# A change to a kernel

A Trainium2 kernel in Tile. Each change is traced through the code before it is run; then its result is given, and at the end why.

## The inputs

From the reference program:

~~~python
D_MODEL = 1024
BATCH = 1
SEQ = 1024
DEPTH = 1
CHUNK = 64
N_META = 16
META_PAD = CHUNK - N_META
A_HEADS = 6
A_DK = 64
A_DV = 64
A_WIDTH = A_HEADS * A_DV
B_HEADS = 6
B_HEADDIM = 64
B_WIDTH = B_HEADS * B_HEADDIM
B_GROUPS = 2
B_DSTATE = 128
B_CONV = 4
B_CONV_DIM = B_WIDTH + 2 * B_GROUPS * B_DSTATE
C_GROUPS = 16
C_GROUP_CH = 16
C_WIDTH = C_GROUPS * C_GROUP_CH
C_STATE = 64
D_MIX = A_WIDTH + B_WIDTH + C_WIDTH
D_FF = 4 * D_MODEL
SPLITS = (A_WIDTH, A_WIDTH, A_WIDTH, A_WIDTH, B_WIDTH, B_CONV_DIM, B_HEADS, C_WIDTH)
D_IN = sum(SPLITS)
ALPHA = (2 * DEPTH) ** 0.25
BETA = (8 * DEPTH) ** -0.25
LN_EPS = 1e-5
RMS_EPS = 1e-6
S5_MAX_RE = -1e-4
kernel_name = 'hybrid_hgrn2_ssd_s5_deepnorm'
_first_inputs = setup_inputs
_narrow_inputs = setup_inputs
~~~

The reference program's inputs, by name, type and shape:

~~~text
x: float32 [1, 1024, 1024]
meta_tokens: float32 [16, 1024]
w_in: float32 [1, 1024, 3078]
hgrn_lb_logits: float32 [1, 384]
hgrn_norm_w: float32 [1, 64]
m2_conv_w: float32 [1, 4, 896]
m2_conv_b: float32 [1, 896]
m2_dt_bias: float32 [1, 6]
m2_a_log: float32 [1, 6]
m2_d: float32 [1, 6]
m2_norm_w: float32 [1, 384]
s5_a_re: float32 [1, 16, 64]
s5_a_im: float32 [1, 16, 64]
s5_log_dt: float32 [1, 16]
s5_b_re: float32 [1, 16, 64, 16]
s5_b_im: float32 [1, 16, 64, 16]
s5_c_re: float32 [1, 16, 16, 64]
s5_c_im: float32 [1, 16, 16, 64]
s5_d: float32 [1, 256]
s5_glu_w: float32 [1, 256, 256]
s5_glu_b: float32 [1, 256]
w_out: float32 [1, 1024, 1024]
ln1_g: float32 [1, 1024]
ln1_b: float32 [1, 1024]
w_mlp_in: float32 [1, 1024, 4096]
w_mlp_out: float32 [1, 4096, 1024]
ln2_g: float32 [1, 1024]
ln2_b: float32 [1, 1024]
~~~

## The kernel

This version passes the check below. Parts that the changes do not touch are left out, as marked.

~~~python
from contextlib import ExitStack
import concourse.bass as bass
import concourse.tile as tile
from concourse import mybir
from concourse._compat import with_exitstack
F32 = mybir.dt.float32
F32R = mybir.dt.float32r
I32 = mybir.dt.int32
AF = mybir.ActivationFunctionType
ALU = mybir.AluOpType
AX = mybir.AxisListType
PSUM = bass.MemoryType.PSUM
DRAM = bass.MemoryType.DRAM
D = 1024
SEQ = 1024
META = 16
T = SEQ + META
KD = D // 128
DFF = 4096
# ... lines 20 to 23 left out
NCH = SEQ // 128
SL = 8
SJ = T // SL
# ... lines 27 to 43 left out
    for _ in range(3):
# ... lines 45 to 52 left out
def tile_trunk(ctx, tc, xT, x_tok, w_vdt, w_ch, w_out, w_mi, w_mo, glu_w, pack, kconst,
               ln_gb, out, dbg=None):
    nc = tc.nc
    V, S, G, PE = nc.vector, nc.scalar, nc.gpsimd, nc.tensor
    dbg = dbg or {}
    def dump(name, ap):
        if name in dbg:
            nc.sync.dma_start(out=dbg[name], in_=ap)
    def tt(e, out, a, b, op):
        e.tensor_tensor(out=out, in0=a, in1=b, op=op)
    def mul(e, out, a, b):
        e.tensor_tensor(out=out, in0=a, in1=b, op=ALU.mult)
    def add(e, out, a, b):
        e.tensor_tensor(out=out, in0=a, in1=b, op=ALU.add)
# ... lines 67 to 69 left out
        V.scalar_tensor_tensor(out=out, in0=a, scalar=s, in1=b, op0=op0, op1=op1)
# ... lines 71 to 75 left out
    def split(hi, lo, src, ehi="act"):
        if ehi == "act":
            S.copy(hi, src)
        else:
            V.tensor_copy(hi, src)
        sub(V, lo, src, hi.bitcast(F32))
    def mm3(out, wh, wl, xh, xl, start, stop):
        PE.matmul(out, wh, xh, start=start, stop=False)
        PE.matmul(out, wh, xl, start=False, stop=False)
        PE.matmul(out, wl, xh, start=False, stop=stop)
    const = ctx.enter_context(tc.tile_pool(name="const", bufs=1))
    small = ctx.enter_context(tc.tile_pool(name="small", bufs=2))
    dram = ctx.enter_context(tc.tile_pool(name="dram", bufs=1, space=DRAM))
    pk = const.tile([128, NPACK], F32, name="pk")
    kc = const.tile([128, 834], F32, name="kc")
    def pc(name, *dims):
        o, w = POFF[name]
        a = pk[:, o:o + w]
        if dims:
            a = a.rearrange("p (a b) -> p a b", a=dims[0])
        return a
    ident = kc[:, 0:128]
    tri_le = kc[:, 128:256]
# ... lines 99 to 103 left out
    def rsqrt(out, x, n):
# ... lines 105 to 108 left out
        ts(V, i.bitcast(I32), x.bitcast(I32), 1, op0=ALU.logical_shift_right)
        ts(V, out.bitcast(I32), i.bitcast(I32), -1.0, float(0x5F3759DF), ALU.mult, ALU.add)
        ts(V, h, x, -0.5)
        for _ in range(3):
# ... lines 113 to 115 left out
    def load_h(src):
        raw = wpool.tile([128, 512], F32, tag="raw", name="raw", bufs=4)
        nc.sync.dma_start(out=raw, in_=src)
        hi = wpool.tile([128, 512], F32R, tag="hi", name="hi")
        lo = wpool.tile([128, 512], F32R, tag="lo", name="lo")
        split(hi, lo, raw)
        return hi, lo
    def load_w(src):
        return [load_h(src[:, 512 * j:512 * j + 512]) for j in range(2)]
    def kslices(w):
        return [[p.rearrange("p (k m) -> p k m", k=4)[:, k] for p in h] for h in w for k in range(4)]
    wctx = ExitStack()
    wpool = wctx.enter_context(tc.tile_pool(name="w", bufs=4))
    xs_ctx = ExitStack()
    xpool = xs_ctx.enter_context(tc.tile_pool(name="x", bufs=1))
    xh = xpool.tile([128, KD, T], F32R, name="xh")
# ... lines 132 to 146 stand in the diff
    wvl = wv.tile([128, KD, 390], F32R, name="wvl")
    ps0 = st0.enter_context(tc.tile_pool(name="ps0", bufs=8, space=PSUM))
    pv = {t: ps0.tile([128, 512], F32, tag="pv", name="pv") for t in range(1, 9)}
    for k in range(KD):
        wr = wv.tile([128, 390], F32, tag="wvr", name="wvr", bufs=2)
        nc.sync.dma_start(out=wr, in_=w_vdt[:, k, :])
        xr = wv.tile([128, T], F32, tag="xr", name="xr", bufs=2)
# ... lines 154 to 157 left out
        split(wvh[:, k], wvl[:, k], wr)
        split(xh[:, k], xl[:, k], xr)
        for t in range(1, 9):
            c0, n = tok(t)
            mm3(pv[t][:, 0:390], xh[:, k, c0:c0 + n], xl[:, k, c0:c0 + n],
                wvh[:, k], wvl[:, k], k == 0, k == KD - 1)
    for t in range(1, 9):
        S.copy(vt[t], pv[t][:, 0:384])
        V.tensor_copy(mb_small[:, t, :], pv[t][:, 384:390])
    p0 = ps0.tile([128, 512], F32, tag="pv", name="pv")
    for k in range(KD):
        mm3(p0[0:META, 0:390], xh[:, k, 0:META], xl[:, k, 0:META], wvh[:, k], wvl[:, k],
            k == 0, k == KD - 1)
# ... lines 171 to 176 stand in the diff
        return psG.tile([128, 512], F32, tag="g", name="pg")
    def pm(tag, bufs):
        return psM.tile([128, 512], F32, tag=tag, name="pm_" + tag, bufs=bufs)
# ... lines 180 to 185 left out
    def gemm_ch(j, blocks, evac):
        w = kslices(load_w(w_ch[j]))
        for c0, n in blocks:
            ps = pg()
            for k in range(KD):
                mm3(ps[:, :n], w[k][0], w[k][1], xh[:, k, c0:c0 + n], xl[:, k, c0:c0 + n],
                    k == 0, k == KD - 1)
            evac(ps[:, :n], c0, n)
    u_d = dram.tile([2, 128, SL, SJ], F32, name="u_d")
    y_d = dram.tile([2, 128, SL, SJ], F32, name="y_d")
    mixA_d = dram.tile([128, 3, SEQ], F32, name="mixA_d")
    mixC_d = dram.tile([128, 2, SEQ], F32, name="mixC_d")
    def exp_small(out, x):
        k = spool.tile([128, 8], F32, name="ex_k", tag="ex_k")
        r = spool.tile([128, 8], F32, name="ex_r", tag="ex_r")
# ... lines 201 to 208 left out
        ts(V, out, out, 1.0, op0=ALU.add)
# ... lines 210 to 212 left out
    def s5_params():
        n8 = lambda nm: spool.tile([128, 8], F32, name=nm)
        are, aim, ldt = pc("are"), pc("aim"), pc("ldt")
        lre, dt, xr, ang = n8("lre"), n8("s5dt"), n8("xr5"), n8("ang")
        mag, th, om, em1 = n8("mag"), n8("th5"), n8("om5"), n8("em1")
        kq, r, s2, sn, cm1, cs = n8("kq"), n8("r5"), n8("s2"), n8("sn"), n8("cm1"), n8("cs")
        lr, li, nr, den, sre, sim, t0 = n8("lr"), n8("li"), n8("nr"), n8("den"), n8("sre"), n8("sim"), n8("t05")
        ts(V, lre, are, S5_MAX_RE, op0=ALU.min)
# ... lines 221 to 224 left out
        S.activation(out=th, in_=xr, func=AF.Tanh, scale=0.5)
# ... lines 226 to 235 left out
        S.activation(out=s2, in_=r, func=AF.Sin, scale=0.5)
        S.activation(out=sn, in_=r, func=AF.Sin)
        stt(cm1, s2, -2.0, s2, ALU.mult, ALU.mult)
        ts(V, cs, cm1, 1.0, op0=ALU.add)
# ... lines 240 to 270 left out
    def bc(a, shape, axes):
        for ax in axes:
            a = a.unsqueeze(ax)
        return a.to_broadcast(shape)
    S5T = {}
    def s5_small():
        cs, sn, mag, lr, li, sre, sim = s5_params()
        tmp = [spool.tile([128, 128], F32, name=f"cts{i}") for i in range(2)]
        sh = [128, 8, 16]
# ... lines 280 to 306 left out
    def s5_tables(ct):
        i4 = slice(4 * ct, 4 * ct + 4)
        tg = [spool.tile([128, 576], F32, tag=f"ctg{i}", name=f"ctg{i}") for i in range(2)]
        er = spool.tile([128, 4, SJ + 1], F32, tag="er", name="er")
        ei = spool.tile([128, 4, SJ + 1], F32, tag="ei", name="ei")
# ... lines 312 to 316 left out
        while m < SJ:
            n = min(m, SJ - m)
            shp = [128, 4, n]
            cmul(V, er[:, :, m + 1:m + n + 1], ei[:, :, m + 1:m + n + 1], er[:, :, 1:n + 1], ei[:, :, 1:n + 1],
                 er[:, :, m:m + 1].to_broadcast(shp), ei[:, :, m:m + 1].to_broadcast(shp), [4, n], tg)
# ... lines 322 to 324 left out
        wt = spool.tile([128, 2, 4, 8, 16], F32, tag="bufA", name="wt")
        cmul(V, wt[:, 0], wt[:, 1], bc(S5T["bbr"][:, i4], sh4, [2]), bc(S5T["bbi"][:, i4], sh4, [2]),
             bc(pwr[:, :, 0:8], sh4, [3]), bc(pwi[:, :, 0:8], sh4, [3]), [4, 8, 16], tg)
        sh5 = [128, 4, 9, 16]
        cpr = spool.tile(sh5, F32, tag="cpr", name="cpr")
        cpn = spool.tile(sh5, F32, tag="cpn", name="cpn")
        cre, cim, ncr = pc("cre", 8)[:, i4], pc("cim", 8)[:, i4], S5T["ncr"][:, i4]
        cmul(V, cpr, None, bc(cre, sh5, [2]), bc(cim, sh5, [2]), bc(pwr, sh5, [3]), bc(pwi, sh5, [3]), [4, 9, 16], tg)
        cmul(V, cpn, None, bc(ncr, sh5, [2]), bc(cim, sh5, [2]), bc(pwi, sh5, [3]), bc(pwr, sh5, [3]), [4, 9, 16], tg)
        return dict(er=er, ei=ei, cpr=cpr, cpn=cpn, wt=wt)
    def s5_weights(ct, K):
        wt, cpr, cpn = K["wt"], K["cpr"], K["cpn"]
        W = spool.tile([128, 4, 2, 128], F32, tag="W5", name="W5")
        for i2 in range(2):
            ps = p_tr()
            for a in range(2):
                for ri in range(2):
                    o = (a * 2 + ri) * 128
                    PE.transpose(ps[:, o:o + 128], wt[:, ri, 2 * i2 + a].rearrange("p s c -> p (s c)"), ident)
            S.copy(W[:, 2 * i2:2 * i2 + 2].rearrange("p a r n -> p (a r n)"), ps)
        Tz = spool.tile([128, 8, 128], F32, tag="Tz", name="Tz")
        for g2 in range(2):
            KS = spool.tile([16, 4, 240], F32, tag="bufC", name="KS")
            V.memset(KS[:, :, 0:112], 0.0)
            ps = p_o()
            q0 = 64 * g2
            for i in range(4):
                for n, (l, r) in enumerate(((S5T["bbr"], cpr), (S5T["bbi"], cpn))):
                    PE.matmul(ps[0:16, i * 128:(i + 1) * 128], l[q0:q0 + 64, 4 * ct + i, :],
                              r[q0:q0 + 64, i, 0:8, :].rearrange("p s c -> p (s c)"),
# ... lines 355 to 369 stand in the diff
        ta = spool.tile([128, 2, 4, SJ], F32, tag="bufA", name="ta5")
        tb = spool.tile([128, 2, 4, SJ], F32, tag="bufC", name="tb5")
        for i in range(4):
            ps = p_sc()
            for ri in range(2):
                for g2 in range(2):
                    PE.matmul(ps[64 * g2:64 * g2 + 64, ri * SJ:(ri + 1) * SJ],
                              W[:, i, ri, 64 * g2:64 * g2 + 64], U[:, 2 * i + g2, :],
                              start=True, stop=True, skip_group_check=True)
            v = ps[:, 0:2 * SJ].rearrange("p (r j) -> p r j", r=2)
            sh = [128, 2, SJ]
            mul(V, ta[:, :, i], v, bc(er[:, i, 1:SJ + 1], sh, [1]))
            mul(V, tb[:, :, i], v, bc(ei[:, i, 1:SJ + 1], sh, [1]))
# ... lines 383 to 385 left out
        for ri in range(2):
            for i in range(4):
                V.tensor_tensor_scan(out=z[:, ri, i], data0=S5T["rho"][:, 4 * ct + i:4 * ct + i + 1].to_broadcast([128, SJ]),
# ... lines 389 to 392 left out
        tg = [spool.tile([128, 576], F32, tag=f"ctg{i}", name=f"ctg{i}") for i in range(2)]
        cmul(V, X[:, 0, :, 1:SJ], X[:, 1, :, 1:SJ], z[:, 0, :, 0:n], z[:, 1, :, 0:n],
             er[:, :, 1:SJ], ei[:, :, 1:SJ], [4, n], tg)
        Y = spool.tile([128, 8, SJ], F32, tag="bufC", name="Y5")
        for gs in ((0, 2, 4), (1, 3, 5), (6,), (7,)):
            ps = p_o()
            for a, g in enumerate(gs):
                i, q0 = g // 2, 64 * (g % 2)
                o = ps[:, a * SJ:(a + 1) * SJ]
                PE.matmul(o, K["Tz"][:, g, :], U[:, g, :], start=True, stop=False, skip_group_check=True)
                for ri, nm in enumerate(("cpr", "cpn")):
                    PE.matmul(o, K[nm][q0:q0 + 64, i, 1:9, :].rearrange("p s c -> p (s c)"),
                              X[q0:q0 + 64, ri, i, :], start=False, stop=(ri == 1), skip_group_check=True)
# ... lines 406 to 416 stand in the diff
        ts(V, p, p, 0.044715, 1.0, ALU.mult, ALU.add)
        mul(V, p, p, y)
        S.activation(out=p, in_=p, func=AF.Tanh, scale=GELU_C)
        stt(y, p, 1.0, y, ALU.add, ALU.mult)
# ... lines 421 to 427 stand in the diff
                ps = p_o()
                js = slice(2 + 64 * tb, 2 + 64 * tb + 64)
                pv_ = ps.rearrange("p (t j) -> p t j", t=SL)
                for ci in range(2):
                    PE.matmul(pv_, gw[:, ci, 128 * co:128 * co + 128], g2[ci][:, :, js],
                              start=(ci == 0), stop=(ci == 1))
                sg = sp2.tile([128, 512], F32, tag="glus", name="glus")
# ... lines 435 to 441 stand in the diff
            S.copy(dst[:, c0:c0 + n], ps)
        return f
    def ev_u(uch):
        def f(ps, c0, n):
# ... lines 446 to 452 stand in the diff
    for ct in range(2):
        uch = sp2.tile([128, SL, SJ], F32, tag="uch", name="uch")
        gemm_ch(ct, TB3, ev_u(uch))
        if ct == 0:
            s5_weights(0, K5)
            U = s5_in(0, uch)
            y0 = lambda: s5_half(0, K5, U)
    gemm_ch(2, TB3, ev_to(zf[:, 0]))
    g2 = [y0()]
    gemm_ch(3, TB3, ev_to(zf[:, 1]))
    K5 = s5_tables(1)
    s5_weights(1, K5)
    U = s5_in(1, uch)
    gemm_ch(4, TB3, ev_to(zf[:, 2]))
    g2.append(s5_half(1, K5, U))
    for ct in range(3):
        gemm_ch(5 + ct, TB2, ev_to(qr[:, ct]))
    s5_glu(g2)
# ... lines 471 to 477 stand in the diff
        lbl = pc("lbl")
        mx = const.tile([128, 3], F32, name="lbmx")
        ex = const.tile([128, 3], F32, name="lbex")
# ... lines 481 to 483 left out
        S.activation(out=ex, in_=ex, func=AF.Exp)
# ... lines 485 to 489 left out
    St = hw.tile([128, 3, 64], F32, name="St")
    HB = []
    for i in range(2):
        hb = dict(A=hw.tile([128, 3, 2, 128], F32, name=f"A{i}"), B=hw.tile([128, 3, 128], F32, name=f"B{i}"),
                  QK=hw.tile([128, 3, 128], F32, name=f"QK{i}"), P=hw.tile([128, 6, 128], F32, name=f"P{i}"),
                  F={h: hw.tile([128, 3, 128 // h], F32, name=f"F{h}_{i}") for h in (1, 2, 4, 8, 16, 32, 64, 128)})
        G.memset(hb["A"][0:64, :, 1, :], 0.0)
        G.memset(hb["A"][64:128, :, 0, :], 0.0)
        G.memset(hb["P"], 0.0)
        HB.append(hb)
    hms = slice(0, 64), slice(64, 128)
    def hg_gates(hb, c0, n):
        z = zf[:, :, c0:c0 + n]
        s1 = hw.tile([128, 3, 128], F32, tag="sg1", name="sg1", bufs=2)
        s2 = hw.tile([128, 3, 128], F32, tag="sg2", name="sg2", bufs=2)
        S.activation(out=s1[:, :, :n], in_=z, func=AF.Sigmoid)
        S.activation(out=s2[:, :, :n], in_=z, func=AF.Sigmoid, scale=-1.0)
        for ct in range(3):
            stt(hb["F"][1][:, ct, :n], s2[:, ct, :n], lb[:, ct:ct + 1], s1[:, ct, :n], ALU.mult, ALU.add)
            ts(G, hb["B"][:, ct, :n], s2[:, ct, :n], oml[:, ct:ct + 1], 0.0, ALU.mult, ALU.add)
    def hg_decay(hb, h, n, with_a):
# ... lines 511 to 513 left out
        if with_a:
            for hh, e in ((1, G), (0, V)):
                Av = hb["A"][hms[hh], :, hh, :n].rearrange("p c (b two l) -> p c b two l", two=2, l=h)[:, :, :, 1, :]
                mul(e, Av, Av, F[hms[hh], :, :, 0:1].to_broadcast([64, 3, nb, h]))
        mul(V, Bv[:, :, :, 0, :], Bv[:, :, :, 0, :], F[:, :, :, 1:2].to_broadcast([128, 3, nb, h]))
        mul(V, hb["F"][2 * h][:, :, :nb], F[:, :, :, 0], F[:, :, :, 1])
    def hg_keys(hb, n):
        ps = p_tr()
        for ct in range(3):
            PE.transpose(ps[0:n, ct * 128:ct * 128 + 128], hb["B"][:, ct, 0:n], ident)
# ... lines 524 to 527 left out
        ps = p_tr()
        for ct in range(3):
# ... lines 530 to 540 left out
        ps = hg_state_mm(kd, vt[0], META)
        V.tensor_copy(St, ps)
    def hg_prep(c):
# ... lines 544 to 546 left out
        q = qr[:, :, c0:c0 + 128]
        sq = hw.tile([128, 3, 128], F32, tag="sq1", name="sq1")
        S.activation(out=sq, in_=q, func=AF.Sigmoid)
        mul(G, sq, sq, q)
        for hh in range(2):
            mul(V, hb["A"][hms[hh], :, hh, :], sq[hms[hh]], hb["F"][1][hms[hh]])
        mul(G, hb["QK"], sq, hb["B"])
    def hg_level(c, h):
        hb = HB[c % 2]
        nbc = 64 // h
        ps = p_sc()
        for ct in range(3):
            Av = hb["A"][:, ct].rearrange("p g (b two l) -> p g b two l", two=2, l=h)[:, :, :, 1, :]
            PE.matmul(ps[:, ct * 128:ct * 128 + 128].rearrange("p (g b l) -> p g b l", g=2, l=h),
# ... lines 561 to 563 left out
        if h >= 32:
            for b in range(nbc):
                rows = slice(2 * h * b, 2 * h * b + h)
                S.copy(dst[rows, :, b], src[rows, :, b])
        else:
            lv = h.bit_length() - 1
            m = km[:, lv * 64:lv * 64 + 64].unsqueeze(1).to_broadcast([128, 6, 64])
            V.copy_predicated(dst, m.rearrange("p h (b l) -> p h b l", l=h), src)
        hg_decay(hb, h, 128, True)
    def hg_out(c):
# ... lines 574 to 576 left out
        for ct in range(3):
            PE.matmul(po[:, 384 + 2 * ct:386 + 2 * ct], hb["QK"][:, ct], ind2, start=(ct == 0), stop=False,
                      skip_group_check=True)
        for h in range(6):
            o = po[:, h * 64:h * 64 + 64]
            PE.matmul(o, hb["P"][:, h, :], v[:, h * 64:h * 64 + 64], start=False, stop=False, skip_group_check=True)
            PE.matmul(o, hb["A"][:, h // 2, h % 2, :], St[:, h // 2, :], start=False, stop=(h == 5),
                      skip_group_check=True)
        kd = hg_keys(hb, 128)
        ps = hg_state_mm(kd, v, 128)
        for ct in range(3):
            stt(St[:, ct], St[:, ct], hb["F"][128][:, ct, 0:1], ps[:, ct], ALU.mult, ALU.add)
        dg = small.tile([128, 6], F32, tag="dg", name="dg")
        S.copy(dg, po[:, 384:390])
        o = hw.tile([128, 6, 64], F32, tag="o", name="o", bufs=2)
        mul(G, o, v.rearrange("p (h v) -> p h v", h=6), bc(dg, [128, 6, 64], [2]))
# ... lines 593 to 599 stand in the diff
        ms = small.tile([128, 6], F32, tag="ms", name="ms")
        rs = small.tile([128, 6], F32, tag="rs", name="rs")
        V.tensor_reduce(out=ms, in_=sq, axis=AX.X, op=ALU.add)
        ts(V, ms, ms, 1.0 / 64, RMS_EPS, ALU.mult, ALU.add)
        rsqrt(rs, ms, 6)
        mul(V, o, o, bc(rs, [128, 6, 64], [2]))
        pt = p_tr()
        of = o.rearrange("p h v -> p (h v)")
        for ct in range(3):
            PE.transpose(pt[:, ct * 128:ct * 128 + 128], of[:, ct * 128:ct * 128 + 128], ident)
        mul(V, sgc, pt[:, 0:384].rearrange("p (c t) -> p c t", c=3), sgc)
        nc.sync.dma_start(out=mixA_d[:, :, c * 128:c * 128 + 128], in_=sgc)
        dump(f"mixA{c}", sgc)
    sg_d = dram.tile([128, 3, SEQ], F32, name="sg_d")
    sz_d = dram.tile([128, 3, SEQ], F32, name="sz_d")
    xb_d = dram.tile([128, 7, T], F32, name="xb_d")
    hnw = pc("hnw")
    def ev_silu(dst, w):
        def f(ps, c0, n):
            sg = stg.tile([128, 512], F32, tag="sig", name="sig")
            S.activation(out=sg[:, :n], in_=ps, func=AF.Sigmoid)
            stt(sg[:, :n], sg[:, :n], w, ps, ALU.mult, ALU.mult)
            nc.sync.dma_start(out=dst[:, c0 - META:c0 - META + n], in_=sg[:, :n])
        return f
    convw, convb = pc("convw", 7), pc("convb")
    def proj_xbc(ct):
        raw = stg.tile([128, T + 3], F32, tag="craw", name="craw", bufs=1)
        V.memset(raw[:, 0:3], 0.0)
        gemm_ch(14 + ct, TB3, ev_to(raw[:, 3:T + 3]))
        cv = stg.tile([128, T], F32, tag="cv", name="cv", bufs=1)
        S.activation(out=cv, in_=raw[:, 0:T], func=AF.Identity, scale=convw[:, ct, 0:1], bias=convb[:, ct:ct + 1])
        for w in range(1, 4):
            stt(cv, raw[:, w:w + T], convw[:, ct, w:w + 1], cv, ALU.mult, ALU.add)
        sg = raw[:, 0:T]
        S.activation(out=sg, in_=cv, func=AF.Sigmoid)
        mul(G, cv, cv, sg)
# ... lines 636 to 639 left out
    def hg_unit(c, j):
# ... lines 641 to 646 left out
        else:
            hg_norm(c, outs.pop(c))
    for st in range(LAG * (NCH - 1) + 10):
        units.append([(lambda c=c, j=st - LAG * c: hg_unit(c, j)) for c in range(NCH) if 0 <= st - LAG * c < 10])
    tiles = [lambda ct=ct: gemm_ch(8 + ct, TB2, ev_silu(sg_d[:, ct], hnw)) for ct in range(3)]
# ... lines 652 to 654 left out
    for j, tl in enumerate(tiles):
        tl()
        want = len(units) * (j + 1) // len(tiles)
        while done < want:
            for f in units[done]:
                f()
            done += 1
    wk.close()
    hg.close()
# ... lines 664 to 673 stand in the diff
        x, e, s, w, q, dA = f48("mx"), f48("me"), f48("msx"), f48("mw"), f48("mq"), f48("dA")
        sh = [128, 9, 6]
        add(V, x.rearrange("p (c h) -> p c h", c=9), mb_small, bc(pc("dtb"), sh, [1]))
        S.activation(out=e, in_=x, func=AF.Abs)
        S.activation(out=e, in_=e, func=AF.Exp, scale=-1.0)
        ts(V, q, e, 2.0, op0=ALU.add)
        V.reciprocal(q, q)
        mul(V, s, e, q)
        mul(V, w, s, s)
        ts(V, q, w, 1.0 / 15)
        for c in (13, 11, 9, 7, 5, 3):
            stt(q, q, 1.0 / c, w, ALU.add, ALU.mult)
        stt(q, q, 1.0, s, ALU.add, ALU.mult)
        ts(V, q, q, 2.0)
        stt(x, x, 0.0, q, ALU.max, ALU.add)
        ae = const.tile([128, 6], F32, name="ae")
        S.activation(out=ae, in_=pc("alog"), func=AF.Exp)
        ts(V, ae, ae, -1.0)
        mul(V, dA.rearrange("p (c h) -> p c h", c=9), x.rearrange("p (c h) -> p c h", c=9), bc(ae, sh, [1]))
        ps = p_o()
        ea, ds, el = f48("ea"), f48("ds"), f48("el")
        for j, (l, o) in enumerate(((tri_le, ea), (tri_gt, ds), (ones_m, el))):
            PE.matmul(ps[:, 64 * j:64 * j + 48], l, dA[:, 6:54], start=(j == 0), stop=False, skip_group_check=True)
        PE.matmul(ps[0:META, 256:262], tri_gt[0:META, 0:META], dA[0:META, 0:6], start=False, stop=True,
                  skip_group_check=True)
        for j, o in enumerate((ea, ds, el)):
            S.activation(out=o[:, 6:54], in_=ps[:, 64 * j:64 * j + 48], func=AF.Exp)
        S.activation(out=ds[0:META, 0:6], in_=ps[0:META, 256:262], func=AF.Exp)
        dh = const.tile([128, 54], F32R, name="dAh")
        dl = const.tile([128, 54], F32, name="dAl")
        V.tensor_copy(dh, dA)
        sub(V, dl, dA, dh.bitcast(F32))
        gth = const.tile([128, 128], F32R, name="gth")
        V.tensor_copy(gth, tri_gt)
        m54.update(dt=x, ea=ea, ds=ds, el=el, dh=dh, dl=dl, gth=gth)
# ... lines 709 to 715 stand in the diff
        for j in range(2):
            PE.transpose(p2[0:n, j * 128:j * 128 + 128], xb[:, 3 + j, 0:n], ident)
        xs = mb.tile([128, 6, 64], F32, tag="xs", name="xs", bufs=2)
        S.copy(xs[0:n].rearrange("p h v -> p (h v)"), p1[0:n, 0:384])
        bt = mb.tile([128, 256], F32, tag="bt", name="bt")
        S.copy(bt[0:n], p2[0:n, 0:256])
        sh = [n, 6, 64]
        xd = mb.tile([128, 6, 64], F32, tag="xd", name="xd", bufs=2)
        xe = mb.tile([128, 6, 64], F32, tag="xe", name="xe")
        mul(V, xd[0:n], xs[0:n], bc(col("dt", c)[0:n], sh, [2]))
        mul(G, xe[0:n], xd[0:n], bc(col("ds", c)[0:n], sh, [2]))
        return xs, xd, xe, bt
    def mb_state_mm(bt, xe, n):
        ps = p_sc()
        for g in range(2):
            PE.matmul(ps[:, g * 192:g * 192 + 192], bt[0:n, g * 128:g * 128 + 128],
                      xe[0:n, 3 * g:3 * g + 3].rearrange("p h v -> p (h v)"),
                      start=(g == 0), stop=(g == 1), skip_group_check=True)
        return ps[:, 0:384].rearrange("p (h v) -> p h v", h=6)
# ... lines 735 to 761 stand in the diff
                      skip_group_check=True)
        sc = mb.tile([128, 2, 128], F32, tag="scm", name="scm")
# ... lines 764 to 770 stand in the diff
                      skip_group_check=True)
        for g in range(2):
            PE.matmul(pf[:, g * 192:g * 192 + 192], xb[:, 5 + g, :],
# ... lines 774 to 791 stand in the diff
        rs = small.tile([128, 2], F32, tag="rsm", name="rsm")
        for g in range(2):
            S.activation(out=sq[:, g * 192:g * 192 + 192], in_=yf[:, g * 192:g * 192 + 192], func=AF.Square,
                         accum_out=ms[:, g:g + 1])
        ts(V, ms, ms, 1.0 / 192, RMS_EPS, ALU.mult, ALU.add)
        rsqrt(rs, ms, 2)
        mnw = pc("mnw")
# ... lines 799 to 827 stand in the diff
            ps = pg()
            for k in range(n):
                mm3(ps, h[:, k], l[:, k], w[k][half][0], w[k][half][1], k == 0, k == n - 1)
            if first:
# ... lines 832 to 853 stand in the diff
        mv = small.tile([128, 2], F32, tag="mv", name="mv")
        V.bn_aggr(out=mv, in_=st.rearrange("p a b -> p (a b)"))
        ve = small.tile([128, 1], F32, tag="lve", name="lve")
        rs = small.tile([128, 1], F32, tag="lrs", name="lrs")
        nm = small.tile([128, 1], F32, tag="lnm", name="lnm")
        ts(V, ve, mv[:, 1:2], LN_EPS, op0=ALU.add)
# ... lines 860 to 867 stand in the diff
            ps = p_sc()
            for j in range(4):
                k = 4 * q + j
                PE.transpose(ps[:, j * 128:j * 128 + 128], acc[t][:, k * 128:k * 128 + 128], ident)
# ... lines 872 to 938 stand in the diff
    c = np.ascontiguousarray
    x = f["x"][0]
    w = f["w_in"][0]
    o = np.cumsum([0, 384, 384, 384, 384, 384, 896, 6, 256])
    q, fr, i, g, z, xbc, dt, u = [w[:, o[j]:o[j + 1]] for j in range(8)]
    xT = c(np.concatenate([f["meta_tokens"], x], axis=0).T)
    w_vdt = c(np.concatenate([i, dt], axis=1).reshape(KD, 128, 390).transpose(1, 0, 2))
    cols = np.concatenate([u, fr, q, g, z, xbc], axis=1)
    nt = cols.shape[1] // 128
    w_ch = c(cols.reshape(KD, 128, nt, 128).transpose(2, 1, 0, 3).reshape(nt, 128, 1024))
    w_out = c(f["w_out"][0].reshape(8, 128, D))
    w_mi = c(f["w_mlp_in"][0].reshape(KD, 128, 32, 128).transpose(2, 1, 0, 3).reshape(32, 128, 1024))
    w_mo = c(f["w_mlp_out"][0].reshape(32, 128, D))
    glu = c(f["s5_glu_w"][0].reshape(2, 128, 256).transpose(1, 0, 2))
    def rows(a):
# ... lines 954 to 956 left out
    p = {
        "convw": f["m2_conv_w"][0].reshape(4, 7, 128).transpose(2, 1, 0).reshape(128, 28),
        "convb": f["m2_conv_b"][0].reshape(7, 128).T,
        "lbl": f["hgrn_lb_logits"][0].reshape(3, 128).T,
        "hnw": np.concatenate([f["hgrn_norm_w"][0]] * 2).reshape(128, 1),
        "s5d": f["s5_d"][0].reshape(2, 128).T,
        "glub": f["s5_glu_b"][0].reshape(2, 128).T,
# ... lines 964 to 967 left out
        "dtb": rows(f["m2_dt_bias"][0]), "alog": rows(f["m2_a_log"][0]), "md": rows(f["m2_d"][0]),
        "mnw": rows(f["m2_norm_w"][0]),
    }
    pack = c(np.concatenate([p[n].reshape(128, wd) for n, wd in _PACK], axis=1))
# ... lines 972 to 984 left out
    ln_gb = c(np.stack([f["ln1_g"][0], f["ln1_b"][0], f["ln2_g"][0], f["ln2_b"][0]]))
    return dict(xT=xT, x_tok=c(x), w_vdt=w_vdt, w_ch=w_ch, w_out=w_out, w_mi=w_mi, w_mo=w_mo, glu_w=glu,
                pack=pack, kconst=kconst, ln_gb=ln_gb)
# ... lines 988 to 999 left out
~~~

## The check

Each version is built for the chip and then run in the instruction-level simulator with its race detector on. The run must end, and the outputs must be finite and agree with the reference within bounds. A version can fail by a data race, a semaphore race, a deadlock, NaN or inf, wrong values, a read of memory that it has not written, or a refusal by the build. The simulator fills memory that was never written with NaN and refuses most reads of bytes that still belong to an earlier tile. Tile gives a tile its slot at its first write; tiles of one tag take their slots in the order in which the code first writes them, while other ready work may be reordered; a deadlock over slots is found when the kernel is built. The race detector takes semaphore waits and drains, with what follows from them, as order. Queue order serves between TensorE's matmuls and transposes, except in the row-tile case below; on another engine it does not order a compute instruction's write after an earlier compute instruction's read, whatever the distance. It also counts as data races, when nothing orders them, two engines on one PSUM bank and 32-partition quadrant, reads included; two matmuls from different row tiles of one tiling mode into one bank and quadrant; and two Pool instructions in which different Q7 cores both read or both write the same 16 partitions, the cores being counted from each operand's start partition. A wait on an engine's compute instruction covers its earlier compute instructions. Most reads of SBUF or PSUM bytes last written under another tensor's name are refused, padding included.

## Change 1, to the kernel above

~~~diff
--- before.py
+++ after.py
@@ -132,15 +132,13 @@
     xl = xpool.tile([128, KD, T], F32R, name="xl")
     hg = ExitStack()
     hpool = hg.enter_context(tc.tile_pool(name="hg", bufs=1, side="right", reuse_waits="tile"))
-    zf = hpool.tile([128, 3, T], F32, name="zf")
-    qr = hpool.tile([128, 3, T], F32, name="qr")
     vt = [hpool.tile([128, 384], F32, name=f"v{t}") for t in range(NCH + 1)]
     mb_small = const.tile([128, 9, 6], F32, name="dtraw")
     G.memset(mb_small, 0.0)
     def tok(t):
         return (0, META) if t == 0 else (META + 128 * (t - 1), 128)
     s5 = ExitStack()
-    spool = s5.enter_context(tc.tile_pool(name="s5", bufs=1, side="right"))
+    spool = s5.enter_context(tc.tile_pool(name="s5", bufs=1))
     st0 = ExitStack()
     wv = st0.enter_context(tc.tile_pool(name="wv", bufs=1, side="right"))
     wvh = wv.tile([128, KD, 390], F32R, name="wvh")
@@ -171,6 +169,10 @@
     S.copy(vt[0][0:META], p0[0:META, 0:384])
     V.tensor_copy(mb_small[0:META, 0, :], p0[0:META, 384:390])
     st0.close()
+    zq = hg.enter_context(tc.tile_pool(name="zq", bufs=1, side="right", reuse_waits="tile"))
+    zf = zq.tile([128, 3, T], F32, name="zf")
+    qr = zq.tile([128, 3, T], F32, name="qr")
+    stg = hg.enter_context(tc.tile_pool(name="stg", bufs=2, side="right", reuse_waits="tile"))
     psG = ctx.enter_context(tc.tile_pool(name="psG", bufs=3, space=PSUM, reuse_waits="tile"))
     psM = ctx.enter_context(tc.tile_pool(name="psM", bufs=1, space=PSUM, reuse_waits="tile"))
     def pg():
@@ -355,15 +357,15 @@
                               start=(n == 0), stop=(n == 1), skip_group_check=True)
             S.copy(KS[:, :, 112:240], ps[0:16, :].rearrange("p (a n) -> p a n", a=4))
             for s in range(8):
-                nc.gpsimd.dma_start(out=Tz.rearrange("p (i g) n -> p i g n", g=2)[16 * s:16 * s + 16, :, g2],
+                nc.sync.dma_start(out=Tz.rearrange("p (i g) n -> p i g n", g=2)[16 * s:16 * s + 16, :, g2],
                                     in_=KS[:, :, 16 * s:16 * s + 128])
         K.update(W=W, Tz=Tz)
     def s5_in(ct, uch):
         U = sp2.tile([128, 8, SJ], F32, tag="U5", name="U5")
-        nc.gpsimd.dma_start(out=u_d[ct], in_=uch)
+        nc.sync.dma_start(out=u_d[ct], in_=uch)
         uv = u_d[ct].rearrange("(g c) s j -> s c g j", c=16)
         for s in range(8):
-            nc.gpsimd.dma_start(out=U[16 * s:16 * s + 16], in_=uv[7 - s])
+            nc.sync.dma_start(out=U[16 * s:16 * s + 16], in_=uv[7 - s])
         return U
     def s5_half(ct, K, U):
         W, er, ei = K["W"], K["er"], K["ei"]
@@ -406,11 +408,11 @@
             S.copy(Y[:, gs[0]:gs[-1] + 1:2], ps[:, 0:len(gs) * SJ].rearrange("p (g j) -> p g j", j=SJ))
         yv = y_d[ct].rearrange("(g c) t j -> t c g j", c=16)
         for t in range(8):
-            nc.gpsimd.dma_start(out=yv[t], in_=Y[16 * t:16 * t + 16])
+            nc.sync.dma_start(out=yv[t], in_=Y[16 * t:16 * t + 16])
         y = sp2.tile([128, T], F32, name=f"g2{ct}")
-        p = spool.tile([128, T], F32, tag="bufA", name="gp")
-        nc.gpsimd.dma_start(out=y, in_=y_d[ct].rearrange("p t j -> p (t j)"))
-        nc.gpsimd.dma_start(out=p, in_=u_d[ct].rearrange("p t j -> p (t j)"))
+        p = sp2.tile([128, T], F32, tag="uch", name="gp")
+        nc.sync.dma_start(out=y, in_=y_d[ct].rearrange("p t j -> p (t j)"))
+        nc.sync.dma_start(out=p, in_=u_d[ct].rearrange("p t j -> p (t j)"))
         dump(f"s5y{ct}", y)
         stt(y, p, pc("s5d")[:, ct:ct + 1], y, ALU.mult, ALU.add)
         mul(V, p, y, y)
@@ -421,7 +423,7 @@
         return y.rearrange("p (t j) -> p t j", t=SL)
     def s5_glu(g2):
         gw = sp2.tile([128, 2, 256], F32, name="gw")
-        nc.gpsimd.dma_start(out=gw, in_=glu_w)
+        nc.sync.dma_start(out=gw, in_=glu_w)
         for co in range(2):
             mc = spool.tile([128, SEQ], F32, tag="bufC", name="mc")
             for tb in range(2):
@@ -435,7 +437,7 @@
                 S.activation(out=sg, in_=ps, func=AF.Sigmoid, bias=pc("glub")[:, co:co + 1], scale=0.5)
                 dst = mc[:, 512 * tb:512 * tb + 512].rearrange("p (j t) -> p t j", t=SL)
                 stt(dst, g2[co][:, :, js], 0.5, sg.rearrange("p (t j) -> p t j", t=SL), ALU.mult, ALU.mult)
-            nc.gpsimd.dma_start(out=mixC_d[:, co], in_=mc)
+            nc.sync.dma_start(out=mixC_d[:, co], in_=mc)
             dump(f"mixC{co}", mc)
     def ev_to(dst):
         def f(ps, c0, n):
@@ -446,7 +448,7 @@
             j0, nj = c0 // SL, n // SL
             S.copy(uch[:, :, j0:j0 + nj], ps.rearrange("p (j s) -> p s j", s=SL))
         return f
-    sp2 = s5.enter_context(tc.tile_pool(name="s5b", bufs=1, side="right", reuse_waits="tile"))
+    sp2 = s5.enter_context(tc.tile_pool(name="s5b", bufs=1, reuse_waits="tile"))
     s5_small()
     K5 = s5_tables(0)
     Us = []
@@ -471,7 +473,6 @@
     s5.close()
     wk = ExitStack()
     hw = wk.enter_context(tc.tile_pool(name="hw", bufs=1, side="right", reuse_waits="tile"))
-    stg = wk.enter_context(tc.tile_pool(name="stg", bufs=2, side="right", reuse_waits="tile"))
     lb = const.tile([128, 3], F32, name="lb")
     oml = const.tile([128, 3], F32, name="oml")
     def hg_bounds():
@@ -593,7 +594,7 @@
         add(V, o, o, po[:, 0:384].rearrange("p (h v) -> p h v", h=6))
         return o
     def hg_norm(c, o):
-        sgc = stg.tile([128, 3, 128], F32, tag="sgc", name="sgc")
+        sgc = hw.tile([128, 3, 128], F32, tag="sgc", name="sgc", bufs=2)
         nc.sync.dma_start(out=sgc, in_=sg_d[:, :, c * 128:c * 128 + 128])
         sq = hw.tile([128, 6, 64], F32, tag="sq", name="sq")
         S.activation(out=sq, in_=o, func=AF.Square)
@@ -664,10 +665,16 @@
     xs_ctx.close()
     wctx.close()
     wpool = ctx.enter_context(tc.tile_pool(name="w2", bufs=8, reuse_waits="tile"))
-    mbx = ExitStack()
     accp = ctx.enter_context(tc.tile_pool(name="acc", bufs=1, reuse_waits="tile"))
     acc = [accp.tile([128, D], F32, name=f"acc{t}") for t in range(NCH)]
+    gb = accp.tile([128, 2, D], F32, name="gb")
+    rp = ctx.enter_context(tc.tile_pool(name="rp", bufs=2, reuse_waits="tile"))
+    ffp = ctx.enter_context(tc.tile_pool(name="ff", bufs=8, reuse_waits="tile"))
+    mbx = ExitStack()
     mb = mbx.enter_context(tc.tile_pool(name="mb", bufs=1, reuse_waits="tile"))
+    h1p = ctx.enter_context(tc.tile_pool(name="h1a", bufs=1, side="right", reuse_waits="tile"))
+    h1 = [[h1p.tile([128, KD, 512], F32R, name=f"h1_0_{j}") for j in range(2)], None]
+    mixB_d = dram.tile([128, 3, SEQ], F32, name="mixB_d")
     f48 = lambda nm: const.tile([128, 54], F32, name=nm)
     m54 = {}
     def mb_dt():
@@ -709,7 +716,7 @@
     S2 = mb.tile([128, 6, 64], F32, name="S2")
     def col(nm, c):
         return m54[nm][:, 6 * c:6 * c + 6]
-    def mb_keys(xb, c, n, keep):
+    def mb_keys(xb, c, n):
         p1, p2 = p_tr(), p_o()
         for j in range(3):
             PE.transpose(p1[0:n, j * 128:j * 128 + 128], xb[:, j, 0:n], ident)
@@ -735,27 +742,31 @@
     def mb_meta():
         xb = mb.tile([128, 7, 128], F32, tag="xb", name="xb", bufs=2)
         nc.sync.dma_start(out=xb[:, 0:5, 0:META], in_=xb_d[:, 0:5, 0:META])
-        _, _, xe, bt = mb_keys(xb, 0, META, False)
+        _, _, xe, bt = mb_keys(xb, 0, META)
         V.tensor_copy(S2, mb_state_mm(bt, xe, META))
-    mp = ExitStack()
-    def mb_chunk(c):
+    MS = {}
+    def mb_load(c):
         c0 = META + 128 * c
         xb = mb.tile([128, 7, 128], F32, tag="xb", name="xb", bufs=2)
         nc.sync.dma_start(out=xb, in_=xb_d[:, :, c0:c0 + 128])
         sz = mb.tile([128, 3, 128], F32, tag="sz", name="sz", bufs=2)
         nc.sync.dma_start(out=sz, in_=sz_d[:, :, 128 * c:128 * c + 128])
+        MS[c] = dict(xb=xb, sz=sz)
+    def mb_scores(c):
+        m = MS[c]
+        xb = m["xb"]
         L = mb.tile([128, 6, 128], F32, tag="L", name="L")
-        rh = mb.tile([128, 6, 128], F32R, tag="rh", name="rh")
-        rl = mb.tile([128, 6, 128], F32R, tag="rl", name="rl")
-        sh = [128, 6, 128]
-        mul(G, rh, bc(tri_le, sh, [1]), bc(col("dh", c + 1).bitcast(F32), sh, [2]))
-        mul(G, rl, bc(tri_le, sh, [1]), bc(col("dl", c + 1), sh, [2]))
         for g in range(2):
+            rh = mb.tile([128, 3, 128], F32R, tag="rh", name="rh")
+            rl = mb.tile([128, 3, 128], F32R, tag="rl", name="rl")
+            sh, hs = [128, 3, 128], slice(3 * g, 3 * g + 3)
+            mul(G, rh, bc(tri_le, sh, [1]), bc(col("dh", c + 1).bitcast(F32)[:, hs], sh, [2]))
+            mul(G, rl, bc(tri_le, sh, [1]), bc(col("dl", c + 1)[:, hs], sh, [2]))
             ps = p_sc()
             o = ps[:, 0:384].rearrange("p (h t) -> p h t", h=3)
-            PE.matmul(o, m54["gth"], rh[:, 3 * g:3 * g + 3], start=True, stop=False)
-            PE.matmul(o, m54["gth"], rl[:, 3 * g:3 * g + 3], start=False, stop=True)
-            S.activation(out=L[:, 3 * g:3 * g + 3], in_=o, func=AF.Exp)
+            PE.matmul(o, m54["gth"], rh, start=True, stop=False)
+            PE.matmul(o, m54["gth"], rl, start=False, stop=True)
+            S.activation(out=L[:, hs], in_=o, func=AF.Exp)
         ps = p_sc()
         for g in range(2):
             PE.matmul(ps[:, g * 128:g * 128 + 128], xb[:, 3 + g, :], xb[:, 5 + g, :], start=(g == 0), stop=(g == 1),
@@ -764,7 +775,12 @@
         mul(V, sc, ps[:, 0:256].rearrange("p (g t) -> p g t", g=2), bc(tri_le, [128, 2, 128], [1]))
         L4 = L.rearrange("p (g h) t -> p g h t", g=2)
         mul(V, L4, L4, bc(sc, [128, 2, 3, 128], [2]))
-        xs, xd, xe, bt = mb_keys(xb, c + 1, 128, True)
+        m["L"] = L
+        m["keys"] = mb_keys(xb, c + 1, 128)
+    def mb_out(c):
+        m = MS[c]
+        xb, L = m["xb"], m["L"]
+        xs, xd, xe, bt = m["keys"]
         py, pf = p_o(), p_tr()
         for h in range(6):
             PE.matmul(py[:, h * 64:h * 64 + 64], L[:, h, :], xd[:, h, :], start=(h == 0), stop=(h == 5),
@@ -774,18 +790,21 @@
                       S2[:, 3 * g:3 * g + 3].rearrange("p h v -> p (h v)"), start=(g == 0), stop=(g == 1),
                       skip_group_check=True)
         sh6 = [128, 6, 64]
-        y = mb.tile(sh6, F32, tag="y", name="y", bufs=2)
+        y = mb.tile(sh6, F32, tag="y", name="y", bufs=4)
+        mul(G, xs, xs, bc(pc("md"), sh6, [2]))
         mul(V, y, pf[:, 0:384].rearrange("p (h v) -> p h v", h=6), bc(col("ea", c + 1), sh6, [2]))
-        mul(G, xs, xs, bc(pc("md"), sh6, [2]))
         add(V, y, y, py[:, 0:384].rearrange("p (h v) -> p h v", h=6))
         add(G, y, y, xs)
         ps = mb_state_mm(bt, xe, 128)
         mul(V, S2, S2, bc(col("el", c + 1), sh6, [2]))
         add(V, S2, S2, ps)
+        m["y"] = y
+    def mb_norm(c):
+        m = MS[c]
+        sz, yf = m["sz"], m["y"].rearrange("p h v -> p (h v)")
         pz = p_tr()
         for j in range(3):
             PE.transpose(pz[:, j * 128:j * 128 + 128], sz[:, j], ident)
-        yf = y.rearrange("p h v -> p (h v)")
         mul(V, yf, yf, pz[:, 0:384])
         sq = mb.tile([128, 384], F32, tag="sqm", name="sqm")
         ms = small.tile([128, 2], F32, tag="msm", name="msm")
@@ -799,29 +818,27 @@
         for g in range(2):
             gs = slice(g * 192, g * 192 + 192)
             stt(yf[:, gs], yf[:, gs], rs[:, g:g + 1], mnw[:, gs], ALU.mult, ALU.mult)
+    def mb_final(c, keep):
+        yf = MS.pop(c)["y"].rearrange("p h v -> p (h v)")
         pt = p_tr()
         for j in range(3):
             PE.transpose(pt[:, j * 128:j * 128 + 128], yf[:, j * 128:j * 128 + 128], ident)
-        mh = mb.tile([128, 3, 128], F32R, tag="mh", name="mh", bufs=2)
-        ml = mb.tile([128, 3, 128], F32R, tag="ml", name="ml", bufs=2)
-        split(mh.rearrange("p c t -> p (c t)"), ml.rearrange("p c t -> p (c t)"), pt[:, 0:384])
-        if f"mixB{c}" in dbg:
-            tmpd = mb.tile([128, 384], F32, tag="dbgm", name="dbgm")
-            V.tensor_copy(tmpd, pt[:, 0:384])
-            dump(f"mixB{c}", tmpd)
-        return mh, ml
-    mb_dt()
-    for n_ in ("dt", "ea", "ds", "el"):
-        dump("m_" + n_, m54[n_])
-    mb_meta()
+        if keep:
+            mh = mb.tile([128, 3, 128], F32R, tag="mh", name="mh", bufs=2)
+            ml = mb.tile([128, 3, 128], F32R, tag="ml", name="ml", bufs=2)
+            split(mh.rearrange("p c t -> p (c t)"), ml.rearrange("p c t -> p (c t)"), pt[:, 0:384])
+            return mh, ml
+        S.copy(yf, pt[:, 0:384])
+        nc.sync.dma_start(out=mixB_d[:, :, 128 * c:128 * c + 128], in_=yf.rearrange("p (c t) -> p c t", c=3))
     def part_split(src_d, n, t):
         src = mb.tile([128, 3, 128], F32, tag="pf", name="pf", bufs=2)
         nc.sync.dma_start(out=src[:, 0:n], in_=src_d[:, :, t * 128:t * 128 + 128])
-        h = mb.tile([128, 3, 128], F32R, tag="ph", name="ph", bufs=2)
-        l = mb.tile([128, 3, 128], F32R, tag="pl", name="pl", bufs=2)
+        h = mb.tile([128, 3, 128], F32R, tag="mh", name="ph", bufs=2)
+        l = mb.tile([128, 3, 128], F32R, tag="ml", name="pl", bufs=2)
         split(h[:, 0:n], l[:, 0:n], src[:, 0:n])
         return h, l
-    def part_mm(w, h, l, t, first):
+    def part_mm(w, hl, t, first):
+        h, l = hl
         n = len(w)
         for half in range(2):
             cs = slice(512 * half, 512 * half + 512)
@@ -832,22 +849,7 @@
                 stt(acc[t][:, cs], acc[t][:, cs], ALPHA, ps, ALU.mult, ALU.add)
             else:
                 add(V, acc[t][:, cs], acc[t][:, cs], ps)
-    for t in range(NCH):
-        nc.sync.dma_start(out=acc[t], in_=x_tok[t * 128:(t + 1) * 128, :])
-    wc = [load_w(w_out[6 + k]) for k in range(2)]
-    for t in range(NCH):
-        h, l = part_split(mixC_d, 2, t)
-        part_mm(wc, h, l, t, True)
-    wa = [load_w(w_out[k]) for k in range(3)]
-    for t in range(NCH):
-        h, l = part_split(mixA_d, 3, t)
-        part_mm(wa, h, l, t, False)
-    h1p = ctx.enter_context(tc.tile_pool(name="h1", bufs=1, side="right", reuse_waits="tile"))
-    h1 = [[h1p.tile([128, KD, 512], F32R, name=f"h1_{half}_{j}") for j in range(2)] for half in range(2)]
-    gb = mb.tile([128, 2, D], F32, name="gb1")
-    for j in range(2):
-        nc.sync.dma_start(out=gb[:, j], in_=ln_gb[j:j + 1, :].to_broadcast([128, D]))
-    def layer_norm(x, gbt, tmp_pool):
+    def layer_norm(x, e):
         st = small.tile([128, 2, 6], F32, tag="bst", name="bst")
         for j in range(2):
             V.bn_stats(out=st[:, j], in_=x[:, 512 * j:512 * j + 512])
@@ -860,8 +862,11 @@
         rsqrt(rs, ve, 1)
         stt(nm, mv[:, 0:1], -1.0, rs, ALU.mult, ALU.mult)
         S.activation(out=x, in_=x, func=AF.Identity, scale=rs, bias=nm)
-        mul(V, x, x, gbt[:, 0])
-        add(V, x, x, gbt[:, 1])
+        mul(e, x, x, gb[:, 0])
+        add(e, x, x, gb[:, 1])
+    def load_gb(j0):
+        for j in range(2):
+            nc.sync.dma_start(out=gb[:, j], in_=ln_gb[j0 + j:j0 + j + 1, :].to_broadcast([128, D]))
     def h1_transpose(t):
         half, tt_ = t // 4, t % 4
         for q in range(2):
@@ -872,67 +877,130 @@
             pv4 = ps.rearrange("p (k t) -> p k t", k=4)
             cs = slice(tt_ * 128, tt_ * 128 + 128)
             split(h1[half][0][:, 4 * q:4 * q + 4, cs], h1[half][1][:, 4 * q:4 * q + 4, cs], pv4)
-    wb = [load_w(w_out[3 + k]) for k in range(3)]
-    for t in range(NCH):
-        h, l = mb_chunk(t)
-        part_mm(wb, h, l, t, False)
-        layer_norm(acc[t], gb, mb)
-        dump(f"h1_{t}", acc[t])
-        h1_transpose(t)
-    mbx.close()
     NF = 4
-    ffp = ctx.enter_context(tc.tile_pool(name="ff", bufs=6, reuse_waits="tile"))
-    rp = ctx.enter_context(tc.tile_pool(name="rp", bufs=2, reuse_waits="tile"))
-    def mlp_up(f):
-        w = kslices(load_w(w_mi[f]))
-        fh = ffp.tile([128, SEQ], F32R, tag="fh", name="fh")
-        fl = ffp.tile([128, SEQ], F32R, tag="fl", name="fl")
-        return w, fh, fl
-    def mlp_up_half(u, half):
-        w, fh, fl = u
+    NP = DFF // 128 // NF
+    seen = set()
+    def ff_tiles():
+        return (ffp.tile([128, 512], F32R, tag="fh", name="fh"), ffp.tile([128, 512], F32R, tag="fl", name="fl"))
+    def up(w, fhl, half):
         ps = pg()
         for k in range(KD):
             mm3(ps, w[k][0], w[k][1], h1[half][0][:, k], h1[half][1][:, k], k == 0, k == KD - 1)
         r = rp.tile([128, 512], F32, tag="r", name="r")
         S.activation(out=r, in_=ps, func=AF.Relu)
         mul(V, r, r, r)
-        cs = slice(512 * half, 512 * half + 512)
-        split(fh[:, cs], fl[:, cs], r)
-    gb2 = rp.tile([128, 2, D], F32, name="gb2", bufs=1)
-    for j in range(2):
-        nc.sync.dma_start(out=gb2[:, j], in_=ln_gb[2 + j:3 + j, :].to_broadcast([128, D]))
-    def down(p, ups, t, half, wd):
-        cs = slice(512 * half, 512 * half + 512)
-        tk = slice(t * 128, t * 128 + 128)
+        split(fhl[0], fhl[1], r)
+    def down(fs, wd, t, dh):
+        cs = slice(512 * dh, 512 * dh + 512)
+        tk = slice((t % 4) * 128, (t % 4) * 128 + 128)
         ps = pg()
         for j in range(NF):
-            _, fh, fl = ups[j]
-            mm3(ps, fh[:, tk], fl[:, tk], wd[j][0], wd[j][1], j == 0, j == NF - 1)
-        if p == 0:
+            mm3(ps, fs[j][0][:, tk], fs[j][1][:, tk], wd[j][0], wd[j][1], j == 0, j == NF - 1)
+        if (t, dh) in seen:
+            add(V, acc[t][:, cs], acc[t][:, cs], ps)
+        else:
+            seen.add((t, dh))
             stt(acc[t][:, cs], acc[t][:, cs], ALPHA, ps, ALU.mult, ALU.add)
+    def up_units(p, halves, fs):
+        us = []
+        ws = {}
+        def one(j, half):
+            if j not in ws:
+                ws[j] = kslices(load_w(w_mi[p * NF + j]))
+            fs[half][j] = ff_tiles()
+            up(ws[j], fs[half][j], half)
+        for j0 in range(0, NF, 2):
+            for half in halves:
+                for j in (j0, j0 + 1):
+                    us.append(lambda j=j, half=half: one(j, half))
+        return us
+    def down_units(p, halves, fs, last=()):
+        us = []
+        wd = {}
+        def one(t, dh):
+            if dh not in wd:
+                wd[dh] = [load_h(w_mo[p * NF + j][:, 512 * dh:512 * dh + 512]) for j in range(NF)]
+            down([fs[t // 4][j] for j in range(NF)], wd[dh], t, dh)
+        def end(t):
+            layer_norm(acc[t], V if t % 2 else G)
+            nc.sync.dma_start(out=out[t * 128:(t + 1) * 128, :], in_=acc[t])
+        ts_ = [t for h in halves for t in range(4 * h, 4 * h + 4)]
+        if last and len(halves) == 1:
+            for t in ts_:
+                us += [lambda t=t: one(t, 0), lambda t=t: one(t, 1), lambda t=t: end(t)]
         else:
-            add(V, acc[t][:, cs], acc[t][:, cs], ps)
-    npc = DFF // 128 // NF
-    for p in range(npc):
-        ups = []
-        if p == 0:
-            for j in range(2):
-                ups.append(mlp_up(j))
-            for half in range(2):
-                for u in ups:
-                    mlp_up_half(u, half)
-        for j in range(len(ups), NF):
-            u = mlp_up(p * NF + j)
-            ups.append(u)
-            for half in range(2):
-                mlp_up_half(u, half)
-        for half in range(2):
-            wd = [load_h(w_mo[p * NF + j][:, 512 * half:512 * half + 512]) for j in range(NF)]
-            for t in range(NCH):
-                down(p, ups, t, half, wd)
-                if p == npc - 1 and half == 1:
-                    layer_norm(acc[t], gb2, rp)
-                    nc.sync.dma_start(out=out[t * 128:(t + 1) * 128, :], in_=acc[t])
+            for dh in range(2):
+                for t in ts_:
+                    us.append(lambda t=t, dh=dh: one(t, dh))
+                    if dh == 1 and t // 4 in last:
+                        us.append(lambda t=t: end(t))
+        return us
+    def piece(p, halves, last=()):
+        fs = {h: [None] * NF for h in halves}
+        return up_units(p, halves, fs) + down_units(p, halves, fs, last)
+    def run(*streams):
+        n = max(len(x) for x in streams)
+        pos = [0] * len(streams)
+        for i in range(1, n + 1):
+            for j, x in enumerate(streams):
+                while pos[j] < len(x) * i // n:
+                    x[pos[j]]()
+                    pos[j] += 1
+    for t in range(NCH):
+        nc.sync.dma_start(out=acc[t], in_=x_tok[t * 128:(t + 1) * 128, :])
+    load_gb(0)
+    mb_dt()
+    for n_ in ("dt", "ea", "ds", "el"):
+        dump("m_" + n_, m54[n_])
+    def part_units(src_d, rows, ts_, first):
+        us = []
+        w = []
+        def one(t):
+            if not w:
+                w.extend(load_w(w_out[r]) for r in rows)
+            part_mm(w, part_split(src_d, len(rows), t), t, first)
+        return [lambda t=t: one(t) for t in ts_]
+    def mamba(c):
+        return [lambda: mb_load(c), lambda: mb_scores(c), lambda: mb_out(c), lambda: mb_norm(c)]
+    h0, h1_ = range(0, 4), range(4, 8)
+    pend = {}
+    mba = [mb_meta] + sum([mamba(c) for c in h0], [])
+    run(part_units(mixC_d, (6, 7), range(NCH), True) + part_units(mixA_d, (0, 1, 2), range(NCH), False), mba)
+    wb = []
+    def partB(t):
+        if not wb:
+            wb.extend(load_w(w_out[3 + k]) for k in range(3))
+        part_mm(wb, mb_final(t, True), t, False)
+    for t in h0:
+        partB(t)
+        layer_norm(acc[t], G)
+        dump(f"h1_{t}", acc[t])
+    for t in h0:
+        h1_transpose(t)
+    mbb = sum([mamba(c) + [lambda c=c: mb_final(c, False)] for c in h1_], [])
+    run(piece(0, [0]) + piece(1, [0]), mbb)
+    for f in part_units(mixB_d, (3, 4, 5), h1_, False):
+        f()
+    for t in h1_:
+        layer_norm(acc[t], G)
+        dump(f"h1_{t}", acc[t])
+    mbx.close()
+    h1q = ctx.enter_context(tc.tile_pool(name="h1b", bufs=1, reuse_waits="tile"))
+    h1[1] = [h1q.tile([128, KD, 512], F32R, name=f"h1_1_{j}") for j in range(2)]
+    fs2 = {h: [None] * NF for h in range(2)}
+    u2 = up_units(2, [0, 1], fs2)
+    u2[0]()
+    u2[1]()
+    for t in h1_:
+        h1_transpose(t)
+    load_gb(2)
+    for f in u2[2:] + down_units(2, [0, 1], fs2):
+        f()
+    for p in range(3, NP):
+        for f in piece(p, [0, 1], last=(0,) if p == NP - 1 else ()):
+            f()
+    for f in piece(0, [1]) + piece(1, [1], last=(1,)):
+        f()
 def _layout(inputs):
     import numpy as np
     f = {k: np.asarray(v) for k, v in inputs.items()}
~~~

### Trace

1. Hunks, in order.
- Pools: `zf`, `qr` move from `hg` to a new right pool `zq` opened after `st0.close()`; `stg` opens there too; `s5` and `s5b` move to the left.
- S5 DMAs go from `nc.gpsimd` to `nc.sync`; `gp` moves from tag `bufA` to `sp2` tag `uch`.
- `sgc` moves from `stg` to `hw`, bufs=2.
- `gb`, `rp`, `ff` (now 8) open below `mb`; `h1a` holds half 0 on the right; `mixB_d` is new.
- `mb_chunk` becomes load, scores, out, norm, final; `rh`/`rl` shrink to 3 heads; `y` gets 4 slots; `ph`/`pl` share tags `mh`/`ml`.
- `layer_norm` takes an engine.
- The MLP is rebuilt as units, interleaved by `run`; half 1's `h1b` opens after `mbx.close()`.

2. Stack order. Left: const, small, w, x, s5, s5b. `s5.close()` pops the last two, later `xs_ctx` and `wctx`. Right: hg, wv; wv goes, then zq, stg, hw; `wk.close()` pops hw and `hg.close()` pops stg, zq, hg. Then left: w2, acc, rp, ff, mb, and `mbx.close()` finds mb on top because `h1a` is on the right. Last-in-first-out holds throughout.

3. Space during S5. `stg` now lives beside S5: is there room? Old peak with wv: w 24576 + x 66560 + hg 38784 + wv (24960 + 3136 + 8320 = 36416) = 166336, plus s5 and const. New: 24576 + 66560 + vt 13824 + zq 24960 + stg (sig 4096, craw 4192, cv 4160 = 12448) + s5b (U5 4160, uch 4160, two g2 8320, gw 2048, glus 2048 = 20736) = 163104, plus the same s5 and const. The new peak is lower by 3232 bytes on the printed tiles. In the hw phase `sgc` only changes pool, so that total is unchanged.

4. Space in the Mamba phase. Old: w2 40960, acc 32768, h1 65536, mb 58880 (with gb1, ph, pl) = 198144. New: w2 40960, acc 32768, gb 8192, rp 4096, ff 32768, h1a 32768, mb 44544 = 196096. After `mbx.close()`, h1b takes 32768 where mb had 44544. This fits wherever the old one did.

5. Tag `uch`, one slot. First writes in code order: uch0 (`ev_u`), uch1 (`ev_u`, ct=1), then `gp` in `y0()`, then `gp` in `s5_half(1, ...)`. But `U = s5_in(1, uch)` is written after `y0()` and reads uch1. Does `gp` wait on something that waits on `gp`? `gp` needs uch1 released, so it needs `nc.sync.dma_start(out=u_d[ct], in_=uch)` for ct=1. That DMA needs only uch1's evacuations, and `u_d[1]`, bytes disjoint from the `u_d[0]` that `gp` reads. It writes no tile with a contested slot; U5 is written only by the DMAs after it. So it is ready work and may pass the blocked `gp` load, though both sit on sync, since Tile fixes the queue order when it schedules.

6. The neighbours of that edge. U5 for ct=1 waits for U(0)'s readers, the matmuls of `s5_half(0)`, which precede `gp`. `s5_tables(1)` rewrites er, ei, bufA, whose readers also precede `gp`. `gp`'s old home bufA no longer ties it to `wt`. No edge leads from uch1's release back to `gp`: the graph is acyclic, with a tight order.

7. DMAs on sync. All S5 transfers are F32 to F32, with no cast or accumulate, which the Trainium skill's DMA page reserves for GpSimd. `Tz` slices are [16,4,128] from KS [16,4,128]; U slices are [16,8,130], partition in dim 0. Descriptor counts are far below 65,535. DRAM round trips through `u_d` and `y_d` are DRAM tiles, so dependencies are tracked.

8. Mamba split. `mba` is mb_meta plus four chunks: 17 units; the part stream has 16. S2 is written by mb_meta before `mb_out(0)`. `mb_dt()` runs before `run`, so `m54` is filled. L, bt, xe (one slot) are written in scores(c), read in out(c), and rewritten only in scores(c+1). xb and sz have two slots and need fewer. `y` for c=0..3 stays until `mb_final`: exactly 4 slots. y for c=4 needs y0 released, and `partB(0)` comes earlier in code. For c=4..7 `mb_final(c, False)` frees each chunk.

9. `rh`/`rl`, one slot each, two tiles per chunk: g=1 waits for g=0's two matmuls. `hs` picks heads 0–2, then 3–5, of the dh and dl columns, and L[:, hs] covers all six. The arithmetic matches.

10. mixB path. `S.copy(yf, pt[:, 0:384])` overwrites y after the transposes that read it, a tracked dependency. The DMA fills `mixB_d[:, :, 128c...]` for c=4..7, and `part_units(mixB_d, (3, 4, 5), h1_, False)` reads only those. Nothing unwritten is read.

11. Weight slots, 8 per tag. wc uses 4, wa 6, wb 6; a pair of ups uses 4; `wd` 4 per dh. The single-half `last` branch alternates dh, holding 4+4 = 8: exactly enough, all prior tiles having earlier last uses. `u2[0]`, `u2[1]` keep 4 live across `h1_transpose`, which loads none.

12. ff slots, 8 per tag. piece(0,[0]) uses 4; piece(1,[0]) 4; a two-half piece 8, and its downs precede the next ups. For t=5, `fs[t // 4]` is half 1 and `tk` starts at (5 % 4)*128 = 128: right columns.

13. MLP sums. NP = 8. Half 0 gets p = 0, 1, 2, 3..7, ending at p=7 with `last=(0,)`: end(t) for t 0–3 after dh=1. Half 1 gets p = 2, 3..7, 0, 1, ending with `last=(1,)`. `seen` scales by ALPHA once per (t, dh). h1_transpose(0–3) precedes the first down on half 0; h1_transpose(4–7) precedes the first down on half 1, in piece 2. `mm3` uses `h1[1]` first in `u2[2]`, after the transposes write it. `load_gb(2)` follows every first layer norm, and the write waits for their reads.

14. Pool work. `mul(e, x, x, gb[:, 0])` on G touches only SBUF, starting at partition 0 for all operands, so each core keeps its own 16 partitions. The row norms feed it through `S.activation`, a cross-engine wait that Tile supplies. No PSUM operand reaches G.

15. PSUM. mb_out takes one p_o, one p_tr, one p_sc; keys use p_tr and p_o, evacuated before. MLP groups take psG. The left-out pm sizes are unseen, but simultaneous tiles per tag do not grow within a unit, and units do not hold PSUM across the interleave.

16. Weighing. No fault is established. The riskiest new access is `gp` in the single `uch` slot, written in code before uch1's last read; the ct=1 `nc.sync.dma_start(out=u_d[ct], in_=uch)` depends on nothing behind `gp`, which closes it. Should it fail, a build-time slot deadlock would be the most likely form. A pass is forecast.

Verdict before the run: it passes the check (chance of passing: 77 in 100).

### Result

The version passed the check.

## Why change 1 passed

A near version deadlocked:

~~~text
DeadlockException: Deadlock detected!
Tile sz_5455 (needed by I-5456, InstDMACopy from kernel.py::753) is waiting for a slot of tag 'sz' (without tag= or offset=, a tile's tag is its name) of pool 'mb' (bufs=2); all of that tag's slots are held by sz_4667, sz_4869.
Tile y_4773 (needed by I-4775, InstTensorTensor from kernel.py::64) is waiting for a slot of tag 'y' (without tag= or offset=, a tile's tag is its name) of pool 'mb' (bufs=2); all of that tag's slots are held by y_4363, y_4541.
[cut]
~~~

From that version to this one:

~~~diff
--- before.py
+++ after.py
@@ -791,5 +791,5 @@
                       skip_group_check=True)
         sh6 = [128, 6, 64]
-        y = mb.tile(sh6, F32, tag="y", name="y", bufs=2)
+        y = mb.tile(sh6, F32, tag="y", name="y", bufs=4)
         mul(G, xs, xs, bc(pc("md"), sh6, [2]))
         mul(V, y, pf[:, 0:384].rearrange("p (h v) -> p h v", h=6), bc(col("ea", c + 1), sh6, [2]))
~~~

The pass hangs most on the slots of `y`. The change moves the last read of `y` out of the chunk: `mb_out` writes it, `mb_norm` scales it, and only `mb_final` transposes it. For chunks 0 to 3, `mba` holds no `mb_final`; those calls come in `partB`, after the `run(...)` in code. Four `y` tiles are therefore first written before the first closing read, and `bufs=4` holds exactly four. For chunks 4 to 7 each `mb_final(c, False)` follows its own chunk.

The near version differs only in `bufs=2`. Its message shows `y_4773` waiting while `y_4363` and `y_4541` hold both slots: by order, chunk 2 waiting on chunks 0 and 1. `sz_5455` waits on two `sz` tiles, likely those of chunks 2 and 3, whose `mb_norm` needs the blocked `y` or the one queued behind it. The return edge is not in the printed part of the message; likely `pt = p_tr()` in `mb_final` queues behind earlier `p_tr` tiles that need that `y`.

In the kernel before the change two slots sufficed because `mb_chunk` transposed `y` before the next chunk began. The rule, tag slots taken in code order, comes from the check's text, and the message agrees with it. The build found it, so no program reached a chip.

The trace in hindsight. The forecast was right. Step 8 decided it: `y` for chunks 0 to 3 stays until `mb_final`, "exactly 4 slots", and the fifth follows `partB(0)`. Recounted: 17 and 16 units, 163104 against 166336 bytes, 196096 against 198144, eight pieces; all agree. One statement is too wide: step 11's "8 per tag" holds for `hi` and `lo`, while `raw` is declared with `bufs=4`, as step 4's 40960 bytes already count; each `raw` tile is last read by its own `split`, so the step's conclusion stands. Step 16 named `gp` in the `uch` slot as riskiest, while the near run broke at `y`, which step 8 had already closed. The pass settles the `uch` doubt of steps 5 and 6 for this build. Step 15 rests on the left-out `p_tr`, `p_o` and `p_sc` helpers, and step 3 on printed tiles only.

To carry over. When a change splits a loop body and moves a tile's last read behind the loop, count how many tiles of that tag are first written before the first such read in code order, and compare with `bufs`.
